# A change to a kernel

A Trainium2 kernel in Tile. Each change is traced through the code before it is run; then its result is given, and at the end why.

## The inputs

From the reference program:

~~~python
D_MODEL = 1024
BATCH = 1
SEQ = 256
DEPTH = 2
NSA_HEADS = 8
NSA_KV_GROUPS = 2
NSA_HEAD_DIM = 64
NSA_BRANCHES = 3
CMP_BLOCK = 32
CMP_STRIDE = 16
CMP_HIDDEN = 256
SEL_BLOCK = 64
N_SELECT = 16
N_LOCAL = 2
WINDOW = 512
NSA_Q_CHUNK = 64
MLA_HEADS = 8
MLA_NOPE_DIM = 64
MLA_ROPE_DIM = 32
MLA_V_DIM = 64
Q_LORA_RANK = 256
KV_LORA_RANK = 128
ATTN_BLOCK = 128
D_FF = 4 * D_MODEL
ROPE_THETA = 10000.0
NORM_EPS = 1e-6
NEG_INF = -1e30
FORCE_BONUS = 1e4
NSA_WIDTH = NSA_HEADS * NSA_HEAD_DIM
NSA_KV_WIDTH = NSA_KV_GROUPS * NSA_HEAD_DIM
MLA_WIDTH = MLA_HEADS * MLA_V_DIM
MIX_WIDTH = NSA_WIDTH + MLA_WIDTH
IN_SIZES = (NSA_WIDTH, NSA_KV_WIDTH, NSA_KV_WIDTH, NSA_KV_WIDTH, NSA_KV_WIDTH,
            NSA_KV_WIDTH, NSA_KV_WIDTH, NSA_BRANCHES * NSA_HEADS,
            Q_LORA_RANK, KV_LORA_RANK, MLA_ROPE_DIM)
IN_WIDTH = sum(IN_SIZES)
kernel_name = "hymba_nsa_mla_hybrid_trunk"
_drawn_inputs = setup_inputs
def setup_inputs(seed: int = 0) -> dict:
    key = jax.random.key(seed)
    ks = jax.random.split(key, 20)
    L = DEPTH
    dk = NSA_HEAD_DIM
    def dense(k, shape, fan_in):
        return jax.random.normal(k, shape, jnp.float32) * fan_in ** -0.5
    def gain(k, shape):
        return 1.0 + 0.02 * jax.random.normal(k, shape, jnp.float32)
    return {
        "x": jax.random.normal(ks[0], (BATCH, SEQ, D_MODEL), jnp.float32),
        "attn_norm": gain(ks[1], (L, D_MODEL)),
        "w_in": dense(ks[2], (L, D_MODEL, IN_WIDTH), D_MODEL),
        "cmp_pos_k": 0.1 * jax.random.normal(ks[3], (L, CMP_BLOCK, dk), jnp.float32),
        "cmp_w1_k": dense(ks[4], (L, CMP_BLOCK * dk, CMP_HIDDEN), CMP_BLOCK * dk),
        "cmp_w2_k": dense(ks[5], (L, CMP_HIDDEN, dk), CMP_HIDDEN),
        "cmp_pos_v": 0.1 * jax.random.normal(ks[6], (L, CMP_BLOCK, dk), jnp.float32),
        "cmp_w1_v": dense(ks[7], (L, CMP_BLOCK * dk, CMP_HIDDEN), CMP_BLOCK * dk),
        "cmp_w2_v": dense(ks[8], (L, CMP_HIDDEN, dk), CMP_HIDDEN),
        "mla_q_norm": gain(ks[9], (L, Q_LORA_RANK)),
        "w_q_up": dense(ks[10], (L, Q_LORA_RANK, MLA_HEADS * (MLA_NOPE_DIM + MLA_ROPE_DIM)), Q_LORA_RANK),
        "mla_kv_norm": gain(ks[11], (L, KV_LORA_RANK)),
        "w_kv_up": dense(ks[12], (L, KV_LORA_RANK, MLA_HEADS * (MLA_NOPE_DIM + MLA_V_DIM)), KV_LORA_RANK),
        "nsa_out_norm": gain(ks[13], (L, NSA_WIDTH)),
        "mla_out_norm": gain(ks[14], (L, MLA_WIDTH)),
        "w_out": dense(ks[15], (L, MIX_WIDTH, D_MODEL), MIX_WIDTH),
        "mlp_norm": gain(ks[16], (L, D_MODEL)),
        "w_ff1": dense(ks[17], (L, D_MODEL, D_FF), D_MODEL),
        "w_ff2": dense(ks[18], (L, D_FF, D_MODEL), D_FF),
        "final_norm": gain(ks[19], (D_MODEL,)),
    }
def setup_inputs(seed=0):
    import zlib
    import numpy as np
    out = dict(_drawn_inputs(seed))
    spreads = {}
    factors = {'cmp_pos_k': 6.66,
     'mla_q_norm': 5.519,
     'mla_kv_norm': 3.257,
     'nsa_out_norm': 4.136,
     'mla_out_norm': 4.479,
     'mlp_norm': 2.98,
     'final_norm': 2.914}
    for name, (base, spread) in spreads.items():
        noise = np.random.default_rng([zlib.crc32(name.encode()), seed]).standard_normal(out[name].shape)
        drawn = base * np.exp(spread * noise) if base else spread * noise
        out[name] = __import__('jax').numpy.asarray(drawn.astype(out[name].dtype))
    for name, factor in factors.items():
        out[name] = (out[name] * factor).astype(out[name].dtype)
    return out
~~~

## The kernel

This version passes the check below. Parts that the changes do not touch are left out, as marked.

~~~python
from contextlib import ExitStack
import numpy as np
import concourse.bass as bass
import concourse.tile as tile
from concourse import mybir
from concourse._compat import with_exitstack
F32 = mybir.dt.float32
F32R = mybir.dt.float32r
BF16 = mybir.dt.bfloat16
AF = mybir.ActivationFunctionType
OP = mybir.AluOpType
AX = mybir.AxisListType
P = 128
L = 2
S = 256
NT = S // P
D = 1024
KC = D // P
H = 8
G = 2
R = 4
DK = 64
NOPE = 64
ROPE = 32
QD = NOPE + ROPE
QL = 256
KVL = 128
FF = 4096
FQ = 1024
NQ = FF // FQ
NCMP = 15
CSTRIDE = 16
CBLOCK = 32
CHID = 256
EPS = 1e-6
NEG = -1e30
# ... lines 37 to 47 stand in the diff
    inv = (np.float32(1.0) / (np.float32(THETA) ** (np.arange(0, dim, 2, dtype=np.float32) / np.float32(dim)))).astype(np.float32)
    ang = np.arange(seq, dtype=np.float32)[:, None] * inv[None, :]
    cos, sin = np.cos(ang).astype(np.float32), np.sin(ang).astype(np.float32)
    return np.concatenate([cos, cos], 1), np.concatenate([-sin, sin], 1)
CST = {}
def _constants():
    parts = []
    def add(name, a):
        a = np.asarray(a, np.float32).reshape(P, -1)
        at = sum(p.shape[1] for p in parts)
        CST[name] = (at, a.shape[1])
        parts.append(a)
# ... lines 60 to 77 left out
    add("bdv", ((hr[None, :] == (i // 32)[:, None]) & (hg[None, :] == ((i // 16) % 2)[:, None])).astype(np.float32))
    return np.ascontiguousarray(np.concatenate(parts, 1))
CONSTANTS = _constants()
def _tiles(w, per):
# ... lines 82 to 114 stand in the diff
        for fb in range(2):
            a = q * FQ + fb * 512
            out += _tiles(inp["w_ff1"][l][:, a : a + 512], 2)
        for nb in range(2):
            out += _tiles(inp["w_ff2"][l][q * FQ : (q + 1) * FQ, nb * 512 : nb * 512 + 512], 2)
    return out
# ... lines 121 to 140 stand in the diff
        self.chains = []
        self.done = {}
        self.free = {k: [0.0] * n for k, n in banks.items()}
        self.count = 0
    def spawn(self, rank, gen):
        self.count += 1
        self.chains.append([rank, self.count, self.t, gen, None])
    def event(self, name, after=0.0):
        self.done[name] = self.t + after * 1.8
    def put(self, bank, after):
        self.free[bank].append(self.t + after * 1.8)
# ... lines 152 to 186 left out
def trunk(ctx: ExitStack, tc: tile.TileContext, x, wst, gains, pos, cw2, cst, out):
    nc = tc.nc
    mm = nc.tensor.matmul
    E = {"v": nc.vector, "g": nc.gpsimd, "s": nc.scalar}.get
    def copy(eng, dst, src):
# ... lines 192 to 208 stand in the diff
        return psum[name].tile([P, 512], F32, name=name)
    X = [const.tile([P, D], F32, name=f"x{t}") for t in range(NT)]
# ... lines 211 to 229 stand in the diff
        a, n = CST[name]
        return cs[:, a : a + n]
    ck = lambda name, t, n: K(name)[:, t * n : (t + 1) * n]
    ident = idt
# ... lines 234 to 242 left out
        for _ in range(n):
            mm(o, zero, zero[:, None, :].to_broadcast([P, 4, P]), start=True, stop=True)
    warm_up(9)
    V = const.tile([P, NT, 2, G, DK], F32, name="V")
    VM = const.tile([P, NT, H, DK], F32, name="VM")
    ones = const.tile([P, 1], F32, name="ones")
    nc.gpsimd.memset(ones, 1.0)
    at_w = [0, 0]
    queue = []
    def lo_eng():
# ... lines 253 to 259 stand in the diff
            nc.sync.dma_start(r[:, :m], wst[at_w[0] : at_w[0] + P * m].rearrange("(p n) -> p n", p=P))
            at_w[0] += P * m
            part = lambda a: [a[:, c * cols : (c + 1) * cols] for c in range(k)]
            if split:
# ... lines 264 to 276 stand in the diff
    def weights(chunks):
        while chunks:
            ask(1 + 4)
            got = queue.pop(0)
            chunks -= len(got)
            yield from got
    def mm3(acc, a, w, start, stop, **k):
        (ah, al), (wh, wl) = a, w
        mm(acc, ah, wh, start=start, stop=False, **k)
        mm(acc, ah, wl, start=False, stop=False, **k)
        mm(acc, al, wh, start=False, stop=stop, **k)
    def dense(acc, a, c0, w, n, chunks, keep=None, wait=None):
        for c, wc in enumerate(w):
            if wait is not None and c % 4 == 0:
                yield "event", wait(c // 4)
# ... lines 292 to 295 left out
    def rstd(ss, n, cols=1):
# ... lines 297 to 300 left out
    def sumsq(src, n, ss=None):
        ss = sm.tile([P, 1], F32, name="ss") if ss is None else ss
        junk = tm.tile([P, 512], BF16, name="junk", bufs=1)
        nc.scalar.activation(junk[:, :n], src, AF.Square, accum_out=ss)
        return ss
    def trans(cols, rows=P, done=True):
        yield "get", "tr"
        tr = PS("tr").rearrange("p (c n) -> p c n", c=4)
        for c, col in enumerate(cols):
            nc.tensor.transpose(tr[:rows, c, :], col, ident)
        if done:
            yield "pe", len(cols) * 107, 0
        return tr
    def split_into(cols, hi, lo):
        n = len(cols)
        tr = yield from trans(cols)
        with urgent():
            nc.scalar.copy(hi, tr[:, :n, :])
            nc.vector.tensor_sub(lo, tr[:, :n, :], hi.bitcast(F32))
        dr.put("tr", 1050)
    def pair(name):
        return [hl.tile([P, KC, P], F32R, name=f"{name}{i}", tag="hl") for i in range(2)]
    def halves_pair(name):
        return [hl.tile([P, 4, S], F32R, name=f"{name}{i}", tag="hl") for i in range(2)]
    def of_tile(h, t):
        return lambda c: [x[:, c % 4, t * P : (t + 1) * P] for x in h[c // 4]]
    mean = [None, None]
    def after_x(t, a, n):
        ss = sumsq(X[t][:, a : a + n], n)
# ... lines 330 to 346 stand in the diff
        a = tm.tile([P, 512], F32, name="ra", tag="tm")[:, :n].rearrange("p (h d) -> p h d", d=dim)
        b = tm.tile([P, 512], F32, name="rb", tag="tm")[:, :n].rearrange("p (h d) -> p h d", d=dim)
        half = dim // 2
        if scale is None:
            nc.vector.tensor_mul(a, src, cos[:, None, :].to_broadcast([P, heads, dim]))
# ... lines 352 to 368 left out
    def layer(l, hT):
        def tag(*k):
            return (l,) + k
        def ev(*k, after=0.0):
# ... lines 373 to 396 stand in the diff
            dr.put("tr", 1944)
            ev("kT", t, br, after=3175)
            if kc is not None:
                tr = yield from trans([kc[:, j * P : (j + 1) * P] for j in range(2)])
                nc.scalar.copy(trc[:, :, t * P : (t + 1) * P], tr[:, :2, :])
                dr.put("tr", 588)
# ... lines 403 to 408 stand in the diff
                        src = trc[g * DK : (g + 1) * DK, a, :].rearrange("p (b c two) -> p c b two", c=8, two=2)[:, :, :, tp]
# ... lines 410 to 416 stand in the diff
            ev("FT", after=1750)
# ... lines 418 to 423 stand in the diff
                nc.scalar.copy(hs[:DK, :, two, :], part)
                nc.vector.tensor_sub(hs[DK:, :, two, :], part, hs[:DK, :, two, :].bitcast(F32))
            dr.put("tr", 630)
            ev("qT", t, after=1260)
        def latent_chain(lat, t):
            tr = yield from trans([lat[:, j * P : (j + 1) * P] for j in range(3)], done=False)
            nc.tensor.transpose(tr[:ROPE, 3, :], kpe[t], ident)
            yield "pe", 428, 0
            hi, lo = latT[t]
            with urgent():
                nc.scalar.copy(hi, tr[:, :3, :])
                nc.vector.tensor_sub(lo, tr[:, :3, :], hi.bitcast(F32))
            nc.vector.tensor_copy(kpT[NOPE:QD, t * P : (t + 1) * P], tr[:ROPE, 3, :])
            dr.put("tr", 1050)
            ev("latT", t, after=2386)
        def hidden_chain(hid):
            hs = tm.tile([P, 512], F32, name="hs", tag="tm")[:, :128]
            nc.scalar.copy(hs, hid)
            dr.put("acc", 500)
            yield "pe", 0, 600
            tr = yield from trans([hs])
# ... lines 445 to 448 left out
            hid = tr[:, 0, :].rearrange("p (j n) -> p j n", j=4)
# ... lines 450 to 479 left out
        def cmp_chain(t):
# ... lines 481 to 499 left out
            den = sm.tile([P, 8], F32, name="den")
# ... lines 501 to 510 left out
            tr = yield from trans([pc.rearrange("p a n -> p (a n)")])
            pctT[t] = at.tile([P, P], F32, name=f"pct{t}")
            nc.scalar.copy(pctT[t], tr[:, 0, :])
            dr.put("tr", 500)
            ev("pct", t, after=500)
        def softmax(s, n, width, scale, gate):
            nm = sm.tile([P, 4], F32, name="nm")[:, :n]
# ... lines 518 to 524 stand in the diff
                nc.scalar.activation(p[:, k], s[:, k], AF.Exp, bias=nm[:, a : a + 1], scale=scale, accum_out=den[:, a : a + 1])
            dr.put("s", 2300)
            nc.vector.reciprocal(den, den)
            if gate is not None:
# ... lines 529 to 535 stand in the diff
            mm(o, identb, maskb[:, None, :].to_broadcast([P, blocks, P]), start=True, stop=False, skip_group_check=True)
        def unit(t, i, g, banks, scores, per_pt, values, gate, scale):
# ... lines 538 to 583 stand in the diff
            dr.put("pv", 400)
            nc.gpsimd.tensor_tensor(r, r, mhalf, op=OP.pow)
            rmix[t, i] = r
            ev("rmix", t, i, after=1200)
        def nsa_unit(t, g):
            nk = t + 1
            per = 2 // nk
            def scores(s, b):
# ... lines 592 to 603 left out
            def values(o, pts):
                for br in range(2):
                    for kt in range(nk):
                        for par in range(2):
                            rows = slice(par * DK, (par + 1) * DK)
                            p = pts[par].rearrange("p (a b k) n -> p a b k n", a=2, b=2)[:, :, br, kt, :] if nk == 2 else pts[par][:, :4].rearrange("p (a b) n -> p a b n", a=2)[:, :, br, :]
                            mm(o[rows], V[:, kt, br, g, :], p, start=br + kt == 0, stop=False, tile_position=(0, par * DK), skip_group_check=True)
                for a in range(2):
                    c = g * 2 + a
                    mm(o[:, a, :], bd["v"][:, 2 * c : 2 * c + 2, :].rearrange("p h d -> p (h d)"), pctT[t], start=False, stop=True, skip_group_check=True)
                return 4 * nk * 250 + 700
# ... lines 615 to 620 left out
        def mla_unit(t, hb):
            nk = t + 1
            per = 4 // nk
            def scores(s, i):
                mask_for(s, per, nk * P, t * P)
                for a in range(per):
                    h = i * per + a
                    k = slice(a * nk * P, (a + 1) * nk * P)
                    mm(s[:, k], qmT[hb][:QD, h, t * P : (t + 1) * P], kmT[hb][:QD, h, : nk * P], start=False, stop=a == per - 1, skip_group_check=True)
                return (216 if t == 0 else 107) + 860
            def values(o, pts):
                for a in range(2):
                    for kt in range(nk):
                        for par in range(2):
                            h = 2 * a + par
                            rows = slice(par * DK, (par + 1) * DK)
                            mm(o[rows, a, :], VM[:, kt, hb * 4 + h, :], pts[0][:, h * nk + kt, :], start=a + kt == 0, stop=kt == nk - 1, tile_position=(0, par * DK), skip_group_check=True)
                return 4 * nk * 125 + 250
            for name in ("kmT", "qmT", "qmR"):
# ... lines 640 to 652 stand in the diff
                wait = lambda half: a(t)[1] + (half,)
                yield "event", wait(0)
                if t == 0 or len(last) < 2:
                    yield "get", "acc"
                    acc = PS("acc")[:, :n]
                    yield from dense(acc, a(t)[0], c0, w if t else weights(chunks), n, chunks, None if t else w, wait)
                    if then is not None:
                        yield "event", then(t)
                    after(t, acc)
                else:
                    at_c = 0
                    for m in last:
                        yield "get", "acc"
                        acc = PS("acc")[:, :m]
                        part = [[x[:, at_c : at_c + m] for x in wc] for wc in w]
                        yield from dense(acc, a(t)[0], c0, part, m, chunks, None, wait)
                        after(t, acc, at_c, m)
                        at_c += m
        def proj_both(a, chunks, n, after):
            accs = []
            w = weights(chunks)
            for c in range(0, chunks, 2):
                pairs = [next(w), next(w)]
                for t in range(NT):
                    if c % 4 == 0:
                        yield "event", a(t)[1] + (c // 4,)
                    if c == 0:
                        yield "get", "s"
                        accs.append(PS("s")[:, :n])
                    h = a(t)[0]
                    for i, wc in enumerate(pairs):
                        mm3(accs[t], h(c + i), wc, c + i == 0, c + i == chunks - 1)
                    yield "pe", 6 * max(107, n / 2.4), 0
                    if c == chunks - 2:
                        after(t, accs[t])
# ... lines 688 to 696 stand in the diff
        def kcs_after(t, acc):
            r = row_scale(t)
            kv = acc.rearrange("p (a g d) -> p a g d", a=4, d=DK)
            kd = tm.tile([P, 512], F32, name="kd", tag="tm")[:, : G * 2 * DK].rearrange("p (g a d) -> p g a d", g=G, a=2)
            rope_to(kd, kv[:, 2], ck("cosk", t, DK), ck("sink", t, DK), G, DK, dup=2, scale=r)
            kc = tm.tile([P, 512], F32, name="kcv", tag="tm")
# ... lines 703 to 709 stand in the diff
            yield from gen
        def q_after(t, acc):
            qr = tm.tile([P, 512], F32, name="qr", tag="tm")
# ... lines 713 to 715 left out
        def kw_after(t, acc):
# ... lines 717 to 722 left out
            nc.vector.tensor_scalar(gt, gt, 1.0, None, op0=OP.add)
            nc.vector.reciprocal(gt, gt)
            gates[t] = gt.rearrange("p (h b) -> p h b", b=3)
# ... lines 726 to 776 stand in the diff
        for t in range(NT):
            yield need("latT", t)
        lat2 = lambda c: [x[:, :, c, :] for x in lats]
# ... lines 780 to 793 left out
        def rotated_T(qr):
            tr = yield from trans([qr[t][:, hb * P : (hb + 1) * P] for hb in range(2) for t in range(NT)])
# ... lines 796 to 812 left out
        for hb in range(2):
            kmT[hb] = hl.tile([P, 4, S], F32, name="kmT", tag="hl")
            qmT[hb] = hl.tile([P, 4, S], F32, name="qmT", tag="hl")
            nc.gpsimd.tensor_copy(kmT[hb][NOPE:QD], kpT[NOPE:QD, None, :].to_broadcast([ROPE, 4, S]))
        yield from rotated()
        for hb in range(2):
            yield from features(wkv, 2, 1, kmT, hb, "kmT", "s")
            yield from features(wq, 0, 2, qmT, hb, "qmT", "v")
            if hb == 0:
                for t in range(NT):
                    yield "get", "acc"
                    acc = PS("acc")
                    mm3(acc, [x[:, 2, :] for x in latT[t]], [x[:, H * NOPE :] for x in wkv[0]], True, True)
                    yield "pe", 640, 0
# ... lines 827 to 833 stand in the diff
                nc.vector.scalar_tensor_tensor(X[t][:, c], acc, scale, X[t][:, c], op0=OP.mult, op1=OP.add)
            dr.put("acc", 1944)
# ... lines 836 to 849 stand in the diff
            c = slice(half * 2, half * 2 + 2)
            hi, lo = (x[:, c, :].rearrange("p c n -> p (c n)") for x in u)
            with urgent():
# ... lines 853 to 855 left out
                sq = tm.tile([P, 512], F32, name="sq", tag="tm")
# ... lines 857 to 895 left out
        for q in range(NQ):
# ... lines 897 to 903 left out
            for nb in range(2):
                last = (l + 1, "attn") if q == NQ - 1 else None
                end = last == (L, "attn") and nb == 1
                yield from down(
                    u, nb, lambda t, acc, a, n: into_x(t, nb * 512 + a, acc, n, last, r2[t]),
# ... lines 909 to 924 stand in the diff
        hs = [tm.tile([P, 512], F32, name="h", tag="tm") for _ in range(2)]
        for a, n in parts:
            yield "event", ("x", t, (L, "attn"), a)
            nc.vector.tensor_mul(hs[a // 512][:, a % 512 : a % 512 + n], X[t][:, a : a + n], g[:, a : a + n])
        v = sm.tile([P, 1], F32, name="rstd")
        nc.gpsimd.tensor_tensor(v, mean[t], mhalf, op=OP.pow)
        for i, h in enumerate(hs):
            if i == 0:
                nc.scalar.activation(h, h, AF.Copy, scale=v)
            else:
# ... lines 935 to 955 stand in the diff
        nc.sync.dma_start(cs, cst)
        nc.vector.tensor_copy(identb, ident)
        nc.vector.tensor_copy(maskb, K("causal"))
# ... lines 959 to 965 left out
def kernel(**inputs):
    import concourse.bacc as _bacc
    from concourse.bass_utils import run_bass_kernel_spmd as _run
    arr = _pack({k: np.asarray(v) for k, v in inputs.items()})
    nc = _bacc.Bacc("TRN2", target_bir_lowering=False, num_devices=1)
    arrays, args = {}, []
    for name in ("x", "wst", "gains", "pos", "cw2", "cst"):
        a = arr[name]
        arrays[f"in_{name}_dram"] = a
        args.append(nc.dram_tensor(f"in_{name}_dram", a.shape, mybir.dt.from_np(a.dtype), kind="ExternalInput").ap())
    args.append(nc.dram_tensor("out_0_dram", (S, D), F32, kind="ExternalOutput").ap())
# ... lines 977 to 980 left out
~~~

## The check

Each version is built for the chip and then run in the instruction-level simulator with its race detector on. The run must end, and the outputs must be finite and agree with the reference within bounds. A version can fail by a data race, a semaphore race, a deadlock, NaN or inf, wrong values, a read of memory that it has not written, or a refusal by the build. The simulator fills memory that was never written with NaN and refuses most reads of bytes that still belong to an earlier tile. Tile gives a tile its slot at its first write; tiles of one tag take their slots in the order in which the code first writes them, while other ready work may be reordered; a deadlock over slots is found when the kernel is built.

## Change 1, to the kernel above

~~~diff
--- before.py
+++ after.py
@@ -37,11 +37,13 @@
 THETA = 10000.0
 ISX = 1.0 / float(np.sqrt(np.float32(QD)))
 W_IN_COLS = 1720
+GCOL = {"attn": 0, "mlp": 8, "mix": 16, "q": 24, "kv": 26}
+GN = 27
 BLOCKS = {
+    "lat": (1304, 416),
     "kcs": (512, 512),
     "q": (0, 512),
     "kw": (1024, 280),
-    "lat": (1304, 416),
 }
 PER_TILE = {"kcs": 2, "q": 2, "kw": 3, "lat": 2}
 def _rope(seq, dim):
@@ -82,33 +84,44 @@
     k, n = w.shape
     c = w.reshape(k // P, P, n)
     return [np.ascontiguousarray(c[a : a + per].transpose(1, 0, 2)).reshape(-1) for a in range(0, k // P, per)]
-def _plan():
+def _plan(l):
     plan = []
-    def add(chunks, per, n, split=True):
-        plan.extend((min(per, chunks - a), n, split) for a in range(0, chunks, per))
-    for name, (_, n) in BLOCKS.items():
-        if name == "lat":
-            add(16, 2, 512, False)
-        add(KC, PER_TILE[name], n)
-    add(1, 1, 1024)
-    add(2, 1, 768)
-    add(16, 2, 512)
+    def add(chunks, per, n, split=True, gain=None):
+        g = None if gain is None else l * GN + GCOL[gain[0]] + gain[1]
+        plan.extend((min(per, chunks - a), n, split, None if g is None else g + a) for a in range(0, chunks, per))
+    def block(name):
+        add(KC, PER_TILE[name], BLOCKS[name][1], gain=("attn", 0))
+    block("lat")
+    block("kcs")
+    add(1, 1, 1024, gain=("kv", 0))
+    add(2, 1, 768, gain=("q", 0))
+    block("q")
+    block("kw")
+    add(16, 2, 512, False)
+    for i in (1, 0):
+        for nb in range(2):
+            add(4, 2, 512, gain=("mix", 4 * i))
     for q in range(NQ):
-        add(32, 2, 512)
+        for fb in range(2):
+            add(8, 2, 512, gain=("mlp", 0))
+        add(16, 2, 512)
     return plan
-PLAN = _plan() * L
+PLAN = [p for l in range(L) for p in _plan(l)]
 def _layer_stream(inp, l):
     out = []
-    w_in = inp["w_in"][l]
-    for name, (a, n) in BLOCKS.items():
-        if name == "lat":
-            out += _tiles(np.concatenate([inp["cmp_w1_k"][l], inp["cmp_w1_v"][l]], 1), 2)
-        out += _tiles(w_in[:, a : a + n], PER_TILE[name])
+    def block(name):
+        a, n = BLOCKS[name]
+        out.extend(_tiles(inp["w_in"][l][:, a : a + n], PER_TILE[name]))
+    block("lat")
+    block("kcs")
     for name, parts in (("w_kv_up", (64, 64)), ("w_q_up", (NOPE, ROPE))):
         w = inp[name][l].reshape(-1, H, sum(parts))
         w = np.concatenate([w[:, :, : parts[0]].reshape(-1, H * parts[0]), w[:, :, parts[0] :].reshape(-1, H * parts[1])], 1)
         out += _tiles(w, 1)
-    for i in range(2):
+    block("q")
+    block("kw")
+    out += _tiles(np.concatenate([inp["cmp_w1_k"][l], inp["cmp_w1_v"][l]], 1), 2)
+    for i in (1, 0):
         for nb in range(2):
             out += _tiles(inp["w_out"][l][i * 512 : i * 512 + 512, nb * 512 : nb * 512 + 512], 2)
     for q in range(NQ):
@@ -121,20 +134,18 @@
 def _pack(inp):
     arr = {"x": inp["x"].reshape(S, D)}
     arr["wst"] = np.concatenate([t for l in range(L) for t in _layer_stream(inp, l)])
-    names = ("attn_norm", "nsa_out_norm", "mla_out_norm", "mlp_norm", "mla_q_norm", "mla_kv_norm")
-    arr["gains"] = np.concatenate([np.concatenate([inp[n][l] for n in names]) for l in range(L)] + [inp["final_norm"]])
+    names = ("attn_norm", "mlp_norm", "nsa_out_norm", "mla_out_norm", "mla_q_norm", "mla_kv_norm")
+    by_rows = [np.concatenate([inp[n][l] for n in names]).reshape(GN, P).T for l in range(L)]
+    arr["gains"] = np.concatenate([np.ascontiguousarray(np.concatenate(by_rows, 1)).reshape(-1), inp["final_norm"]])
     pos = np.stack([inp["cmp_pos_k"], inp["cmp_pos_v"]], 1)
     pos = pos.reshape(L, 2, 16, 2, DK).transpose(0, 4, 1, 3, 2).reshape(L, DK, 64)
-    mix = np.concatenate([inp["nsa_out_norm"], inp["mla_out_norm"]], 1).reshape(L, KC, P).transpose(0, 2, 1)
     arr["pos"] = np.concatenate([pos, pos], 1)
-    arr["pos"] = np.concatenate([arr["pos"], mix], 2)
     w2k = inp["cmp_w2_k"].reshape(L, 2, P, DK).transpose(0, 2, 1, 3)
     w2v = inp["cmp_w2_v"].reshape(L, 2, P, DK).transpose(0, 2, 1, 3)
     w2k = np.concatenate([w2k, w2k], 3).reshape(L, P, 256)
     arr["cw2"] = np.concatenate([w2k, w2v.reshape(L, P, 128)], 2)
     arr["cst"] = CONSTANTS
     return {k: np.ascontiguousarray(v) for k, v in arr.items()}
-GL = 3 * 1024 + 384
 class Driver:
     def __init__(self, banks):
         self.t = 0.0
@@ -192,17 +203,17 @@
         (nc.scalar.copy if eng == "s" else E(eng).tensor_copy)(dst, src)
     pool = lambda name, n, **k: ctx.enter_context(tc.tile_pool(name=name, bufs=n, **k))
     const = pool("const", 1)
-    raw_p = pool("raw", 6)
+    raw_p = pool("raw", 5)
     wp = pool("wsplit", 6)
-    hl = pool("hl", 13)
-    gp = pool("gain", 2)
+    hl = pool("hl", 15)
     tm = pool("tm", 6)
     at = pool("at", 1)
     pp = pool("pp", 4)
     sm = pool("sm", 4)
     BANKS = {"acc": 2, "s": 3, "tr": 2, "pv": 1}
     psum = {k: pool(f"ps_{k}", n, space=bass.MemoryType.PSUM) for k, n in BANKS.items()}
-    dr = Driver(BANKS)
+    PT = {"p": 4, "pt1": 4, "pt2": 3}
+    dr = Driver({**BANKS, **PT})
     def urgent():
         return tc.high_priority(offset=100)
     def PS(name):
@@ -211,19 +222,8 @@
     def load_x(t, nb):
         n = slice(nb * 512, nb * 512 + 512)
         nc.sync.dma_start(X[t][:, n], x[t * P : (t + 1) * P, n])
-    goff = {"attn": (0, 1024), "mlp": (2048, 1024), "lat": (3072, 384)}
-    def gain(l, name, halves=()):
-        o, n = goff[name] if l < L else (0, 1024)
-        o += l * GL
-        t = gp.tile([P, n], F32, name=f"g_{name}", tag="glat" if name == "lat" else "g", bufs=1 if name == "lat" else 2)
-        if halves:
-            m = n // len(halves)
-            for i, also in enumerate(halves):
-                nc.sync.dma_start(t[:, i * m : i * m + m], gains[o + i * m : o + i * m + m].partition_broadcast(P))
-                also()
-        else:
-            nc.sync.dma_start(t, gains[o : o + n].partition_broadcast(P))
-        return t
+    gcols = const.tile([P, L * GN], F32, name="gcols")
+    g_final = const.tile([P, D], F32, name="g_final")
     idt = const.tile([P, P], F32, name="idt")
     cs = const.tile([P, cst.shape[1]], F32, name="cs")
     def K(name):
@@ -253,7 +253,7 @@
         return "v" if at_w[1] <= 2 or at_w[1] % (len(PLAN) // L) % 2 == 1 else "g"
     def ask(n):
         while at_w[1] < len(PLAN) and len(queue) < n:
-            k, cols, split = PLAN[at_w[1]]
+            k, cols, split, g0 = PLAN[at_w[1]]
             at_w[1] += 1
             m = k * cols
             r = raw_p.tile([P, 1024], F32, name="raw")
@@ -264,13 +264,16 @@
                 hi = wp.tile([P, 1024], F32R, name="whi")
                 lo = wp.tile([P, 1024], F32R, name="wlo")
                 eng = lo_eng()
-                def cuts(n):
-                    step = m // n
-                    return [slice(a, a + step) for a in range(0, m, step)]
-                for v in cuts(2):
-                    nc.scalar.copy(hi[:, v], r[:, v])
-                for v in cuts({"v": 2, "g": 2}[eng]):
-                    E(eng).tensor_sub(lo[:, v], r[:, v], hi[:, v].bitcast(F32))
+                step = m // 2 if g0 is None or k == 1 else cols
+                for i, a in enumerate(range(0, m, step)):
+                    v = slice(a, a + step)
+                    if g0 is None:
+                        nc.scalar.copy(hi[:, v], r[:, v])
+                        E(eng).tensor_sub(lo[:, v], r[:, v], hi[:, v].bitcast(F32))
+                    else:
+                        g = gcols[:, g0 + (i if k > 1 else 0) :][:, :1]
+                        nc.scalar.activation(hi[:, v], r[:, v], AF.Copy, scale=g)
+                        E(eng).scalar_tensor_tensor(lo[:, v], r[:, v], g, hi[:, v].bitcast(F32), op0=OP.mult, op1=OP.subtract)
                 queue.append(list(zip(part(hi), part(lo))))
             else:
                 queue.append(part(r))
@@ -330,17 +333,12 @@
         r = sm.tile([P, 1], F32, name="mean", bufs=6)
         nc.gpsimd.tensor_scalar(r, ss, 1.0 / D, EPS if a == 0 else mean[t], op0=OP.mult, op1=OP.add)
         mean[t] = r
-    def norm(t, nb, g, hT, tag):
+    def norm(t, nb, hT, tag):
         yield "event", ("x", t, tag, nb * 512)
         if hT[nb] is None:
             hT[nb] = halves_pair(f"h{nb}")
-        h = tm.tile([P, 512], F32, name="h", tag="tm")
-        n = slice(nb * 512, nb * 512 + 512)
-        with urgent():
-            nc.vector.tensor_mul(h, X[t][:, n], g[:, n])
-        yield "pe", 0, 700
         c = slice(t * P, (t + 1) * P)
-        yield from split_into([h[:, j * P : (j + 1) * P] for j in range(4)], *(x[:, :, c] for x in hT[nb]))
+        yield from split_into([X[t][:, nb * 512 + j * P :][:, :P] for j in range(4)], *(x[:, :, c] for x in hT[nb]))
         dr.event(("h", t, tag, nb), 1105)
     def rope_to(dst, src, cos, sin, heads, dim, dup=1, scale=None):
         n = heads * dim
@@ -373,24 +371,22 @@
             dr.event(tag(*k), after)
         def need(*k):
             return "event", tag(*k)
-        posg = at.tile([P, 64 + KC], F32, name="posg")
-        posl = posg[:, :64].rearrange("p (a b c) -> p a b c", a=2, b=2)
-        g_mix = posg[:, 64:]
+        posl = at.tile([P, 2, 2, 16], F32, name="posl")
         w2 = at.tile([P, 384], F32, name="w2")
         hM = [None, None]
-        kT = [hl.tile([P, G, 2, S], F32R, name=f"kT{i}", tag="hl") for i in range(2)]
-        qT = [hl.tile([P, H, P], F32R, name=f"qT{t}", tag="hl") for t in range(NT)]
+        kT, qT = [], []
         trc = at.tile([P, 2, S], F32, name="kcT")
         rx, r2 = [None, None], [None, None]
         gates, latT, kpe, kmT, qmT, pctT = ([None, None] for _ in range(6))
-        mixT, squares, rmix = [None, None], {}, {}
+        mixT, squares, rmix = {}, {}, {}
         lats = []
         kpT = at.tile([P, S], F32, name="kpT")
         bd = {}
-        FT = hl.tile([P, 2, 16, G, 16], F32, name="FT", tag="hl")
-        nc.gpsimd.memset(FT[:, :, :, :, NCMP:], 0.0)
+        FT = []
         def key_chain(kd, t, br, kc=None):
             tr = yield from trans([kd[:, g, :, :].rearrange("p a d -> p (a d)") for g in range(G)])
+            if not kT:
+                kT.extend(hl.tile([P, G, 2, S], F32R, name=f"kT{i}", tag="hl") for i in range(2))
             hi, lo = (k[:, :, br, t * P : (t + 1) * P] for k in kT)
             nc.scalar.copy(hi, tr[:, :G, :])
             nc.vector.tensor_sub(lo, tr[:, :G, :], hi.bitcast(F32))
@@ -403,6 +399,8 @@
                 if t == 1:
                     dr.spawn(1, later(1959, fill()))
         def fill():
+            FT.append(hl.tile([P, 2, 16, G, 16], F32, name="FT", tag="hl"))
+            nc.gpsimd.memset(FT[0][:, :, :, :, NCMP:], 0.0)
             for a in range(2):
                 for g in range(G):
                     for tp in range(2):
@@ -410,7 +408,7 @@
                         rows = slice(tp * DK, (tp + 1) * DK)
                         for off in range(2):
                             nc.gpsimd.tensor_add(
-                                FT[rows, a, off * 8 : off * 8 + 8, g, :NCMP],
+                                FT[0][rows, a, off * 8 : off * 8 + 8, g, :NCMP],
                                 src[:, :, off : off + NCMP],
                                 posl[g * DK : (g + 1) * DK, a, tp, off * 8 : off * 8 + 8][:, :, None].to_broadcast([DK, 8, NCMP]),
                             )
@@ -418,6 +416,8 @@
             yield "pe", 0, 0
         def query_chain(qr, t):
             tr = yield from trans([qr[:, c * P : (c + 1) * P] for c in range(4)])
+            if not qT:
+                qT.extend(hl.tile([P, H, P], F32R, name=f"qT{i}", tag="hl") for i in range(NT))
             hs = qT[t].rearrange("p (c two) n -> p c two n", two=2)
             for two in range(2):
                 part = tr[two * DK : two * DK + DK]
@@ -518,7 +518,7 @@
             nc.vector.tensor_reduce(nm, s.rearrange("p (a k) -> p a k", k=width), axis=AX.X, op=OP.max, negate=True)
             if scale != 1.0:
                 nc.vector.tensor_scalar(nm, nm, scale, None, op0=OP.mult)
-            p = pp.tile([P, 512], F32, name="p")
+            p = pp.tile([P, 512], F32, name="p", bufs=PT["p"])
             den = sm.tile([P, 4], F32, name="dn")[:, :n]
             for a in range(n):
                 k = slice(a * width, (a + 1) * width)
@@ -529,7 +529,7 @@
                 dg = den.rearrange("p (r b) -> p r b", b=2)
                 nc.vector.tensor_mul(dg, dg, gate)
             pa = p.rearrange("p (a k) -> p a k", k=width)
-            nc.vector.tensor_mul(pa, pa, den[:, :, None].to_broadcast([P, n, width]))
+            nc.gpsimd.tensor_mul(pa, pa, den[:, :, None].to_broadcast([P, n, width]))
             return p
         def mask_for(s, blocks, step, off):
             o = s.rearrange("p (a k) -> p a k", k=step)[:, :, off : off + P]
@@ -538,46 +538,52 @@
             nk = t + 1
             ps, when, pts = [], [], []
             for b in banks:
+                yield "get", "p"
                 yield "get", "s"
                 s = PS("s")
                 cost = scores(s, b)
                 yield "pe", cost, 0
                 ps.append(softmax(s, 4 // nk, nk * P, scale, gate(b)))
-                when.append(dr.t + 2900 * 1.8)
+                when.append(dr.t + 3500 * 1.5)
             for a in range(len(banks)):
                 yield "until", when[a]
+                if a % per_pt == 0:
+                    yield "get", f"pt{per_pt}"
+                    pts.append(pp.tile([P, 4 * per_pt, P], F32, name=f"pt{per_pt}", bufs=PT[f"pt{per_pt}"]))
                 tr = yield from trans([ps[a][:, c * P : (c + 1) * P] for c in range(4)])
-                if a % per_pt == 0:
-                    pts.append(pp.tile([P, 8, P], F32, name="pt"))
+                dr.put("p", 0)
                 copy("s", pts[-1][:, a % per_pt * 4 : a % per_pt * 4 + 4, :], tr)
                 dr.put("tr", 900)
             yield "pe", 0, 900
             if i == 0:
                 yield need("pct", t)
             yield "get", "pv"
-            pv = PS("pv")
-            yield "pe", values(pv[:, : 2 * P].rearrange("p (a n) -> p a n", a=2), pts), 0
-            if mixT[t] is None:
-                mixT[t] = pair(f"m{t}")
-            sq = sm.tile([P, 2, P], F32, name="sq", bufs=3)
+            pv = PS("pv")[:, : 2 * P]
+            yield "pe", values(pv.rearrange("p (a n) -> p a n", a=2), pts), 0
+            for _ in pts:
+                dr.put(f"pt{per_pt}", 0)
+            if (t, i) not in mixT:
+                mixT[t, i] = hl.tile([P, 2, 4, P], F32R, name=f"m{t}{i}", tag="hl")
+            hi, lo = (mixT[t, i][:, k, g * 2 : g * 2 + 2, :].rearrange("p c n -> p (c n)") for k in range(2))
+            sq = tm.tile([P, 512], F32, name="sq", tag="tm")[:, : 2 * P]
             with urgent():
-                for a in range(2):
-                    c = i * 4 + g * 2 + a
-                    col, (hi, lo) = pv[:, a * P : (a + 1) * P], (m[:, c, :] for m in mixT[t])
-                    nc.scalar.activation(hi, col, AF.Copy, scale=g_mix[:, c : c + 1])
-                    nc.vector.scalar_tensor_tensor(lo, col, g_mix[:, c : c + 1], hi.bitcast(F32), op0=OP.mult, op1=OP.subtract)
-            nc.scalar.activation(sq.rearrange("p a n -> p (a n)"), pv[:, : 2 * P], AF.Square)
+                nc.scalar.copy(hi, pv)
+                nc.vector.tensor_sub(lo, pv, hi.bitcast(F32))
+            nc.scalar.activation(sq, pv, AF.Square)
             dr.put("pv", 1100)
-            nc.vector.tensor_add(sq[:, 0, :], sq[:, 0, :], sq[:, 1, :])
-            if (t, i) not in squares:
-                squares[t, i] = sq
+            first = (t, i) not in squares
+            if first:
+                squares[t, i] = at.tile([P, P], F32, name=f"sq{t}{i}")
+            sqs = squares[t, i]
+            nc.vector.tensor_add(sqs, sq[:, :P], sq[:, P:] if first else sqs)
+            if first:
                 return
-            nc.vector.tensor_add(sq[:, 0, :], sq[:, 0, :], squares[t, i][:, 0, :])
-            ev("mix", t, i, 0, after=1100)
+            nc.vector.tensor_add(sqs, sqs, sq[:, P:])
+            ev("mix", t, i, 0, after=900)
             yield "pe", 0, 1500
             yield "get", "pv"
             ss = PS("pv")
-            mm(ss[:, :1], sq[:, 0, :], ones, start=True, stop=True)
+            mm(ss[:, :1], sqs, ones, start=True, stop=True)
             yield "pe", 220, 0
             r = sm.tile([P, 1], F32, name="rm", bufs=4)
             nc.vector.tensor_scalar(r, ss[:, :1], 1.0 / 512, EPS, op0=OP.mult, op1=OP.add)
@@ -640,13 +646,13 @@
                 yield need(name, hb)
             for kt in range(nk):
                 yield need("VM", kt)
-            yield from unit(t, 1, hb, list(range(nk)), scores, 2, values, lambda b: None, ISX)
+            yield from unit(t, 1, hb, list(range(nk)), scores, nk, values, lambda b: None, ISX)
         for t in range(NT):
             for g in range(G):
-                dr.spawn([3, 4][t], nsa_unit(t, g))
+                dr.spawn([5, 6][t], nsa_unit(t, g))
             dr.spawn(2, cmp_chain(t))
             for hb in range(2):
-                dr.spawn([5, 6][t], mla_unit(t, hb))
+                dr.spawn([3, 4][t], mla_unit(t, hb))
         def proj(a, c0, chunks, n, after, last=(), then=None):
             w = []
             for t in range(NT):
@@ -688,9 +694,10 @@
         hin = lambda t: (of_tile(hT, t), ("h", t, tag("attn")))
         def row_scale(t):
             if rx[t] is None:
-                rx[t] = sm.tile([P, 2], F32, name="rx", bufs=4)
+                rx[t] = sm.tile([P, 4], F32, name="rx", bufs=4)
                 nc.gpsimd.tensor_tensor(rx[t][:, 0:1], mean[t], mhalf, op=OP.pow)
-                nc.gpsimd.tensor_scalar(rx[t][:, 1:2], rx[t][:, 0:1], -1.0, None, op0=OP.mult)
+                for i, f in enumerate((-1.0, QL**-0.5, KVL**-0.5)):
+                    nc.gpsimd.tensor_scalar(rx[t][:, i + 1 : i + 2], rx[t][:, 0:1], f, None, op0=OP.mult)
             return rx[t][:, 0:1]
         def scaled(dst, src, t):
             nc.scalar.activation(dst, src, AF.Copy, scale=row_scale(t))
@@ -703,7 +710,7 @@
             rope_to(kc[:, :128].rearrange("p (g d) -> p g d", d=DK), kv[:, 0], ck("cosk", t, DK), ck("sink", t, DK), G, DK, scale=r)
             scaled(kc[:, 128:256], acc[:, 128:256], t)
             scaled(V[:, t, 0], kv[:, 3], t)
-            dr.put("s" if l == 0 else "acc", 1500)
+            dr.put("acc", 1500)
             dr.spawn(1, later(3468, key_chain(kd, t, 0, kc)))
         def later(ns, gen):
             yield "pe", 0, ns
@@ -726,51 +733,29 @@
             dr.put("acc", 1800)
             dr.spawn(1, later(2592, key_chain(kd, t, 1)))
         def lat_after(t, acc):
+            rs = row_scale(t)
             lat = tm.tile([P, 512], F32, name="lat", tag="tm")[:, :384]
-            raw = tm.tile([P, 512], F32, name="latr", tag="tm")
-            scaled(raw[:, :416], acc, t)
-            dr.put("acc", 540)
-            acc = raw
             ssl = sm.tile([P, 2], F32, name="ssl")
             junk = tm.tile([P, 512], BF16, name="junk", bufs=1)
-            nc.scalar.activation(junk[:, :QL], acc[:, :QL], AF.Square, scale=QL**-0.5, accum_out=ssl[:, 0:1])
-            nc.scalar.activation(junk[:, :KVL], acc[:, QL : QL + KVL], AF.Square, scale=KVL**-0.5, accum_out=ssl[:, 1:2])
+            nc.scalar.activation(junk[:, :QL], acc[:, :QL], AF.Square, scale=rx[t][:, 2:3], accum_out=ssl[:, 0:1])
+            nc.scalar.activation(junk[:, :KVL], acc[:, QL : QL + KVL], AF.Square, scale=rx[t][:, 3:4], accum_out=ssl[:, 1:2])
             r = rstd(ssl, 1, 2)
             kp = sm.tile([P, ROPE], F32, name="kpe", bufs=2)
-            rope_to(kp[:, None, :], acc[:, 384:416].rearrange("p (h d) -> p h d", h=1), ck("cosb", t, ROPE), ck("sinb", t, ROPE), 1, ROPE)
+            rope_to(kp[:, None, :], acc[:, 384:416].rearrange("p (h d) -> p h d", h=1), ck("cosb", t, ROPE), ck("sinb", t, ROPE), 1, ROPE, scale=rs)
             kpe[t] = kp
-            nc.vector.scalar_tensor_tensor(lat[:, :QL], acc[:, :QL], r[:, 0:1], g_lat[:, :QL], op0=OP.mult, op1=OP.mult)
-            nc.vector.scalar_tensor_tensor(lat[:, QL:], acc[:, QL : QL + KVL], r[:, 1:2], g_lat[:, QL:], op0=OP.mult, op1=OP.mult)
+            nc.vector.tensor_scalar(lat[:, :QL], acc[:, :QL], rs, r[:, 0:1], op0=OP.mult, op1=OP.mult)
+            nc.vector.tensor_scalar(lat[:, QL:], acc[:, QL : QL + KVL], rs, r[:, 1:2], op0=OP.mult, op1=OP.mult)
+            dr.put("s" if l == 0 else "acc", 3500)
             if t == 0:
                 lats[:] = [hl.tile([P, NT, 3, P], F32R, name=f"lat{i}", tag="hl") for i in range(2)]
                 for j in range(NT):
                     latT[j] = [x[:, j] for x in lats]
             dr.spawn(1, later(2900, latent_chain(lat, t)))
         ask(4)
-        nc.sync.dma_start(posg, pos[l])
-        yield from proj_both(hin, KC, 512, kcs_after) if l == 0 else proj(hin, 0, KC, 512, kcs_after)
-        g_lat = gain(l, "lat")
+        yield from proj_both(hin, KC, 416, lat_after) if l == 0 else proj(hin, 0, KC, 416, lat_after)
+        nc.sync.dma_start(posl, pos[l].rearrange("p (a b c) -> p a b c", a=2, b=2))
         nc.sync.dma_start(w2, cw2[l])
-        yield from proj(hin, 0, KC, 512, q_after)
-        yield from proj(hin, 0, KC, 280, kw_after)
-        yield "rank", 2.5
-        yield need("FT")
-        yield "get", "acc"
-        hid = PS("acc")[:, :128]
-        for ch, r in enumerate(weights(16)):
-            for j in range(4):
-                a, hf = divmod(j, 2)
-                mm(
-                    hid[32 * j : 32 * j + 32, :],
-                    FT[:, a, ch].rearrange("p g b -> p (g b)"),
-                    r[:, a * 256 + hf * 128 : a * 256 + hf * 128 + 128],
-                    start=ch == 0,
-                    stop=ch == 15,
-                    tile_position=(0, 32 * j),
-                )
-            yield "pe", 300, 0
-        dr.spawn(1, hidden_chain(hid))
-        yield from proj(hin, 0, KC, 416, lat_after)
+        yield from proj(hin, 0, KC, 512, kcs_after)
         yield "rank", 9
         wkv = list(weights(1))
         wq = list(weights(2))
@@ -827,7 +812,24 @@
                     copy("s", VM[:, t], acc.rearrange("p (h d) -> p h d", d=DK))
                     dr.put("acc", 963)
                     ev("VM", t, after=900)
-        yield "rank", 9
+        yield from proj(hin, 0, KC, 512, q_after)
+        yield from proj(hin, 0, KC, 280, kw_after)
+        yield need("FT")
+        yield "get", "acc"
+        hid = PS("acc")[:, :128]
+        for ch, r in enumerate(weights(16)):
+            for j in range(4):
+                a, hf = divmod(j, 2)
+                mm(
+                    hid[32 * j : 32 * j + 32, :],
+                    FT[0][:, a, ch].rearrange("p g b -> p (g b)"),
+                    r[:, a * 256 + hf * 128 : a * 256 + hf * 128 + 128],
+                    start=ch == 0,
+                    stop=ch == 15,
+                    tile_position=(0, 32 * j),
+                )
+            yield "pe", 300, 0
+        dr.spawn(1, hidden_chain(hid))
         def into_x(t, a, acc, n, last, scale):
             c = slice(a, a + n)
             with urgent():
@@ -836,14 +838,15 @@
             if last:
                 after_x(t, a, n)
                 dr.event(("x", t, last, a), 960)
-        g_mlp = gain(l, "mlp")
         for nb in range(2):
             for t in range(NT):
-                dr.spawn(0, norm(t, nb, g_mlp, hM, tag("mlp")))
-        for nb in range(2):
-            yield from proj(lambda t: (lambda c: [x[:, c, :] for x in mixT[t]], tag("mix", t, 0)), 0, 4, 512, lambda t, acc: into_x(t, nb * 512, acc, 512, None, rmix[t, 0]), then=lambda t: tag("rmix", t, 0))
-        for nb in range(2):
-            yield from proj(lambda t: (lambda c: [x[:, c, :] for x in mixT[t]], tag("mix", t, 1)), 4, 4, 512, lambda t, acc: into_x(t, nb * 512, acc, 512, tag("mlp"), rmix[t, 1]), then=lambda t: tag("rmix", t, 1))
+                dr.spawn(0, norm(t, nb, hM, tag("mlp")))
+        for i in (1, 0):
+            for nb in range(2):
+                yield from proj(
+                    lambda t: (lambda c: [mixT[t, i][:, k, c, :] for k in range(2)], tag("mix", t, i)), 0, 4, 512,
+                    lambda t, acc: into_x(t, nb * 512, acc, 512, None if i else tag("mlp"), rmix[t, i]), then=lambda t: tag("rmix", t, i),
+                )
         hN = begin(l + 1)
         def squared_relu(acc, u, half):
             r = tm.tile([P, 512], F32, name="relu", tag="tm")
@@ -909,16 +912,16 @@
                     [(0, 256), (256, 256)] if end else [(0, 512)],
                 )
         return hN
-    def begin(l, halves=()):
-        g = gain(l, "attn", halves)
+    def begin(l):
         h = [None, None]
         if l == L:
+            nc.sync.dma_start(g_final, gains[L * GN * P :].partition_broadcast(P))
             for t in range(NT):
-                dr.spawn(0, finish(t, g))
+                dr.spawn(0, finish(t, g_final))
         else:
             for nb in range(2):
                 for t in range(NT):
-                    dr.spawn(0, norm(t, nb, g, h, (l, "attn")))
+                    dr.spawn(0, norm(t, nb, h, (l, "attn")))
         return h
     def finish(t, g):
         parts = [(0, 512), (512, 512)] if t == 0 else [(0, 512), (512, 256), (768, 256)]
@@ -935,21 +938,18 @@
                 nc.vector.tensor_scalar(h, h, v, None, op0=OP.mult)
             (nc.sync if i else nc.scalar).dma_start(out[t * P : (t + 1) * P, i * 512 : i * 512 + 512], h)
     def main():
-        def load_a():
-            nc.sync.dma_start(idt, cst[:, :P])
-            load_x(1, 0)
-            ask(2)
-        def load_b():
-            load_x(1, 1)
-            ask(5)
-        def next_x():
-            load_a()
-            load_x(0, 1)
         load_x(0, 0)
-        h = begin(0, (next_x, load_b))
+        nc.sync.dma_start(idt, cst[:, :P])
+        nc.sync.dma_start(gcols, gains[: L * GN * P].rearrange("(p n) -> p n", p=P))
+        load_x(1, 0)
+        ask(2)
+        load_x(0, 1)
+        load_x(1, 1)
+        h = begin(0)
+        ask(5)
         for t in range(NT):
             for nb in range(2):
-                dr.event(("x", t, (0, "attn"), nb * 512), [2000, 5000, 2600, 5500][2 * t + nb])
+                dr.event(("x", t, (0, "attn"), nb * 512), [1800, 3500, 2600, 4200][2 * t + nb])
         for nb in range(2):
             for t in range(NT):
                 after_x(t, nb * 512, 512)
~~~

### Trace

1. Hunks in order.
 - `BLOCKS` is reordered; `GCOL` and `GN = 27` are new.
 - `_plan(l)` yields four fields per entry, with a gain column; the stream order changes.
 - `_pack` writes gains column-wise and drops `mix` from `pos`.
 - Pools: raw 6 to 5, hl 13 to 15, `gain` removed. Driver banks `p`, `pt1`, `pt2` are added.
 - `gcols` and `g_final` are new const tiles.
 - `ask` folds gains into `whi`/`wlo`. `norm` transposes X directly.
 - `kT`, `qT` and `FT` are allocated late.
 - `softmax` multiplies on GpSimd. `unit` changes p/pt handling, `mixT` and `squares`.
 - `rx` has four columns, and `lat_after` reads PSUM.
 - New layer order: lat, kcs, MLA, q, kw, compression, then w_out with i=1 before i=0.
 - `begin` loses its load through `gain(l, "attn", halves)`, and `main` the callbacks passed with it.

2. Does each weight tile meet its own plan entry? Plan: lat 8 chunks, kcs 8, one of 1024, two of 768, q 8, kw 8 (3,3,2), 16 unsplit, w_out i=1 then i=0 (4 chunks, two nb), then per q two ff1 blocks of 8 and 16 chunks of ff2. `_layer_stream` emits block lat, block kcs, w_kv_up, w_q_up, q, kw, cmp, w_out `for i in (1, 0)`, ff1 twice, ff2 twice (8 chunks each). The two agree. Consumption is `proj_both(hin, KC, 416, lat_after)`, kcs, `weights(1)`, `weights(2)`, q, kw, `weights(16)`, four w_out projections, MLP. It agrees too.

3. Gain columns. Names are attn 1024, mlp 1024, nsa 512, mla 512, q 256, kv 128, so 3456 = 27·128. Column starts are 0, 8, 16, 24, 26, as in `GCOL`. The array becomes [128, 54] row-major, and the DMA reads 6912 floats as `(p n) -> p n`. For mix with i=1 the offset is 20, which is mla, matching rows 512.. of w_out. `g_final` reads the 1024 floats from 6912 on.

4. Column per chunk in `ask`. lat tile 0: k=2, cols=416, step=416, i=0,1 give g0, g0+1. The last lat tile starts at a=6 and uses 6,7. kw's last tile has k=2 at a=6. w_kv_up: k=1, step 512, two passes, both column g0. w_q_up: two tiles, columns 24 and 25, step 384. ff2: g0 is None, k=2, step 512. All of m is covered each time. `hi = w·g` rounded and `lo = w·g - hi` rebuild the gained weight.

5. Are the operands legal? `gcols` is [P,1] fp32 in SBUF, allowed as an ACTIVATE scale and a pointer scalar. The `"g"` case issues `scalar_tensor_tensor` on GpSimd with SBUF operands only. The Trainium skill does not say whether GpSimd takes this form; this stays an unproven spot. The GpSimd `tensor_mul` in `softmax` touches only p and den, both SBUF.

6. `lat_after`. `rs = row_scale(t)` writes rx columns 0 to 3 before `rx[t][:, 2:3]` is read. The sum is Σ(x·rx·QL^-0.5)², the same mean as before. `tensor_scalar(..., rs, r[:, 0:1])` has two fp32 pointers and one PSUM input. `rope_to` gets `scale=rs` on a PSUM source, the path that kcs already takes with `kv[:, 2]`; its body is left out. Gains removed here reappear in w_q_up and w_kv_up through columns 24 to 26.

7. Driver banks. Layer 0 takes `"s"` in `proj_both`, and `lat_after` puts `"s" if l == 0 else "acc"`. kcs now uses `proj` in both layers and puts `"acc"`. One put follows each get.

8. `norm`: transposes read X while residual updates later write it. Mean statistics come from X without gain, as before. Scaling by the row rms happens after the projection, so the products agree. Tile orders the later X writes.

9. `unit` indices. `mixT[t, i]` is [P,2,4,128], and g takes chunks 2g, 2g+1. The projection reads `mixT[t, i][:, k, c, :]`, c=0..3, with both g written before `ev("mix", t, i, 0)`. squares: the first unit stores sq0+sq1; the second adds its own sq0 to sqs, then sq1. `ones` sums 512 squares. The event key `tag("mix", t, i) + (0,)` matches. With i=0 last, `last` is `tag("mlp")`, so `after_x` sees the completed X.

10. hl slots, 4096 bytes each, 15 of them. Live before qT: hT 4, kT 2, FT 1, kmT/qmT 4, mixT for i=1 2, which is 13; lats 2 are finished by the VM and feature matmuls emitted before q. qT makes 15. Does `mixT[0,0]` need a sixteenth while kw still reads hT? A unit with i=0 yields `need("pct", t)`, and pct needs the hidden matmuls emitted after kw, so hT's last reader is already in the code. The 4 slots of hT cover the two i=0 tiles. Whether the step behind the qmR event takes an hl slot is in left-out lines.

11. p and pt. `values` for NSA at t=1 needs 16 blocks of 128, so four p tiles held at once, all four of `PT["p"]`. Can two such units each hold some and block? A unit does `get p` then `get s`. If g=0 waited for `s` and g=1 took a p meanwhile, neither could reach four. Unhindered, g=0 gets three s banks, and even its fourth p is taken before it waits for the fourth s. The interleaving rests on event times and on Driver's run method, which is left out.

12. The pt shapes: `pt1` is 4 blocks and `pt2` 8. MLA with nk=1 reads `pts[0][:, h, :]`, h up to 3; nk=2 reads up to index 7. NSA at t=0 reads `[:, :4]`. All fit, if the left-out NSA call passes nk, the only value that gives `pts[1]` at t=0 and 8 blocks at t=1.

13. Space per partition: hl +8192, raw -4096, gain -9728, g_final +4096, gcols +216, pp from 24576 to 28672, sq -3072 plus 2048. Growth is about 1.7 KiB. The total includes tiles in left-out lines and cannot be formed.

14. FT: the memset fills column 15 and the adds fill 0..14 for both halves, before `ev("FT")`. kT and qT are written before their events. posl is loaded after lat and ahead of `fill`. `g_final` is written once, at l == L.

15. Weighing: plan, stream, gains and slot lifetimes agree on the printed lines. The riskiest new access is `mixT[t, 0]` in a full hl pool, closed by `yield need("pct", t)` coming before its allocation. What remains are the four-p hold of the NSA units and the GpSimd operation form, neither shown to fail. The forecast is a pass, with a slot or driver deadlock as the main alternative.

Verdict before the run: it passes the check (chance of passing: 68 in 100).

### Result

The version was refused by the build.

~~~text
ValueError: I-154: Engine Pool is invalid for TensorScalarPtr instruction. Must be DVE. A scalar_tensor_tensor runs only on the Vector engine (DVE), and the compiler refuses the program. Use nc.vector.scalar_tensor_tensor
  line 965, in trunk: dr.run()
  line 183, in run: kind, *what = next(c[3])
  line 949, in main: ask(5)
  line 276, in ask: E(eng).scalar_tensor_tensor(lo[:, v], r[:, v], g, hi[:, v].bitcast(F32), op0=OP.mult, op1=OP.subtract)
~~~

## Trying a fix

The build refuses a `scalar_tensor_tensor` on engine Pool: that form runs only on DVE. Step 5 of the trace left this operation open. `lo_eng()` returns "v" or "g" by the count `at_w[1]`, and `ask` calls `E(eng).scalar_tensor_tensor(lo[:, v], ...)`, so a gained tile that draws "g" goes to `nc.gpsimd`. The stack ends there, under `ask(5)` in `main`. Before the change the same choice of engine only issued `tensor_sub`, which Pool accepts. The repair must form `r * g - hi` on an engine that takes the operation. `nc.vector` does so in one instruction and leaves `lo_eng` free for the ungained tiles, whereas forcing "v" there would move their `tensor_sub` too. No other printed line issues this operation on Pool.

~~~diff
--- before.py
+++ after.py
@@ -274,5 +274,5 @@
                         g = gcols[:, g0 + (i if k > 1 else 0) :][:, :1]
                         nc.scalar.activation(hi[:, v], r[:, v], AF.Copy, scale=g)
-                        E(eng).scalar_tensor_tensor(lo[:, v], r[:, v], g, hi[:, v].bitcast(F32), op0=OP.mult, op1=OP.subtract)
+                        nc.vector.scalar_tensor_tensor(lo[:, v], r[:, v], g, hi[:, v].bitcast(F32), op0=OP.mult, op1=OP.subtract)
                 queue.append(list(zip(part(hi), part(lo))))
             else:
~~~

Every gained low half is now formed on DVE, with the operand form that `unit` used before the change, so this refusal cannot recur. The values and tile counts stay the same; only more work lands on the Vector queue. The refusal came while the code was still being traced, so it may hide a later fault: the `hl` slots, the four `p` tiles, or the space total that the trace could not form. A pass remains more likely than not. Chance of passing: 66 in 100.

The patched version passed the check.

The run confirms that the refusal is gone and that no later fault, in slots, the four `p` tiles or space, was hidden behind it for the check; the patched version was not run on a chip. The patch cures the fault. It gives up sharing the gained tiles' low halves with GpSimd; ungained tiles still alternate. The printed code shows no other place to mend.

## Why change 1 failed

The rule comes from the message: `scalar_tensor_tensor` is a Vector engine operation. Counts 1 and 2 in `lo_eng` give "v", as does the odd count 3; count 4 gives "g". That fourth entry is the last `lat` tile, which has gain `("attn", 0)`, so the refusal comes on every build. Until the change, a "g" tile was protected because its low half needed only a subtraction.

On a chip. The build refuses this version, so no program exists and nothing reaches a chip.

The trace in hindsight. Step 5 stood at the right line, wrote "this stays an unproven spot", and left it open. Step 15 then counted it among things "neither shown to fail" and forecast a pass, which treats the lack of a found refusal as consent. Step 4 checked columns and coverage but never ran `lo_eng` for the first tiles, which would have shown that the open question had to be met on the first `lat` block.

The printed code held a warning. The old `unit` wrote `nc.vector.scalar_tensor_tensor`, as do `into_x` and the old `lat_after`, while `E(eng)` in `ask` carried only `tensor_sub`. That is precedent rather than proof, but enough to lower the chance well below 68.

Step 11 rightly left the order of the `p` and `s` gets to Driver's run method, which is left out; the patched version leaves that code as it was and ran to its end. The arithmetic of steps 3 and 13 recounts correctly.

To carry over. When an operation behind a switchable engine such as `E(eng)` is replaced, run the selector for the first trips and confirm that every engine it can return accepts the new instruction; `scalar_tensor_tensor` must stay on `nc.vector`.
